# A change to a kernel

A Trainium2 kernel in Tile. Each change is traced through the code before it is run; then its result is given, and at the end why.

## The inputs

From the reference program:

~~~python
D_MODEL = 2048
BATCH = 1
SEQ = 256
DEPTH = 2
D_MIX = D_MODEL
A_HEADS = 4
A_HEAD_DIM = 128
A_QK_HALF = A_HEAD_DIM // 2
D_A = A_HEADS * A_HEAD_DIM
B_HEADS = 8
B_HEAD_DIM = 128
D_B = B_HEADS * B_HEAD_DIM
DILATED_PATTERNS = ((128, 1), (512, 4), (2048, 16))
D_C = D_MIX - D_A - D_B
CONV_WIDTH = 31
BLOCK = 128
N_BUCKETS = 32
MAX_DISTANCE = 2048
N_ATTN_HEADS = A_HEADS + B_HEADS
ALPHA = (2 * DEPTH) ** 0.25
BETA = (8 * DEPTH) ** -0.25
EPS = 1e-5
IN_SIZES = (D_A, D_A, D_A, D_A,
            D_B, D_B, D_B, D_B,
            D_C, D_C, D_C)
D_IN = sum(IN_SIZES)
IN_OFFSETS = [int(o) for o in np.cumsum(IN_SIZES)[:-1]]
kernel_name = "hymba_diff_dilated_conformer_deepnorm"
_drawn_inputs = setup_inputs
def setup_inputs(seed: int = 0) -> dict:
    key = jax.random.key(seed)
    ks = jax.random.split(key, 14)
    nrm = jax.random.normal
    return {
        "x": nrm(ks[0], (BATCH, SEQ, D_MODEL), jnp.float32),
        "w_in": nrm(ks[1], (DEPTH, D_MODEL, D_IN), jnp.float32) * D_MODEL ** -0.5,
        "diff_lambda": 0.1 * nrm(ks[2], (DEPTH, 4, A_QK_HALF), jnp.float32),
        "diff_head_gain": 1.0 + 0.02 * nrm(ks[3], (DEPTH, A_HEAD_DIM), jnp.float32),
        "conv_dw": nrm(ks[4], (DEPTH, CONV_WIDTH, D_C), jnp.float32) * CONV_WIDTH ** -0.5,
        "conv_b": 0.02 * nrm(ks[5], (DEPTH, D_C), jnp.float32),
        "conv_ln_g": 1.0 + 0.02 * nrm(ks[6], (DEPTH, D_C), jnp.float32),
        "conv_ln_b": 0.02 * nrm(ks[7], (DEPTH, D_C), jnp.float32),
        "conv_pw": nrm(ks[8], (DEPTH, D_C, D_C), jnp.float32) * D_C ** -0.5,
        "w_out": nrm(ks[9], (DEPTH, D_MIX, D_MODEL), jnp.float32) * (D_MIX ** -0.5 * BETA),
        "ln_g": 1.0 + 0.02 * nrm(ks[10], (DEPTH, D_MODEL), jnp.float32),
        "ln_b": 0.02 * nrm(ks[11], (DEPTH, D_MODEL), jnp.float32),
        "rel_bias": 0.5 * nrm(ks[12], (N_BUCKETS, N_ATTN_HEADS), jnp.float32),
    }
def setup_inputs(seed=0):
    import zlib
    import numpy as np
    out = dict(_drawn_inputs(seed))
    spreads = {}
    factors = {'diff_lambda': 2.93,
     'diff_head_gain': 32.122,
     'conv_b': 8.0,
     'conv_ln_g': 29.133,
     'conv_ln_b': 30.773}
    for name, (base, spread) in spreads.items():
        noise = np.random.default_rng([zlib.crc32(name.encode()), seed]).standard_normal(out[name].shape)
        drawn = base * np.exp(spread * noise) if base else spread * noise
        out[name] = __import__('jax').numpy.asarray(drawn.astype(out[name].dtype))
    for name, factor in factors.items():
        out[name] = (out[name] * factor).astype(out[name].dtype)
    return out
~~~

## The kernel

This version passes the check below.

~~~python
import math
from collections import deque
from contextlib import ExitStack
import concourse.bass as bass
import concourse.tile as tile
from concourse import mybir
from concourse._compat import with_exitstack
F32 = mybir.dt.float32
F32R = mybir.dt.float32r
AF = mybir.ActivationFunctionType
OP = mybir.AluOpType
AX = mybir.AxisListType
D = 2048
S = 256
DEPTH = 2
KT = D // 128
AH, BH = 4, 8
HD = 128
CW = 31
DC = 512
D_IN = 7680
NH = AH + BH
NB = 32
EPS = 1e-5
ALPHA = (2 * DEPTH) ** 0.25
LAM_INIT = [0.8 - 0.6 * math.exp(-0.3 * i) for i in range(DEPTH)]
OFF = dict(aq=0, ak=512, av=1024, ag=1536, bq=2048, bk=3072, bv=4096, bg=5120, cu=6144, cglu=6656, cg=7168)
NEG = -1e30
NREV = 384
N_RAW = 5
N_HI = 6
N_U4 = 9
SLACK = 1
N_WARM = 12
@with_exitstack
def kernel_body(
    ctx: ExitStack,
    tc: tile.TileContext,
    x: bass.AP,
    xt: bass.AP,
    w_in: bass.AP,
    w_out: bass.AP,
    conv_pw: bass.AP,
    chan: bass.AP,
    diff_lambda: bass.AP,
    ln_g: bass.AP,
    ln_b: bass.AP,
    rel_bias: bass.AP,
    onehot: bass.AP,
    rowmask: bass.AP,
    ident_in: bass.AP,
    out: bass.AP,
):
    nc = tc.nc
    const = ctx.enter_context(tc.tile_pool(name="const", bufs=1))
    wp = ctx.enter_context(tc.tile_pool(name="wp", bufs=1))
    big = ctx.enter_context(tc.tile_pool(name="big", bufs=1))
    work = ctx.enter_context(tc.tile_pool(name="work", bufs=1))
    dram = ctx.enter_context(tc.tile_pool(name="dram", bufs=1, space=bass.MemoryType.DRAM))
    psum = ctx.enter_context(tc.tile_pool(name="psum", bufs=1, space=bass.MemoryType.PSUM))
    ctx.enter_context(tc.manual_schedule())
    def acc_tile():
        return psum.tile([128, 4, 256], F32, tag="acc", name="acc", bufs=2)
    def aux_tile():
        return psum.tile([128, 512], F32, tag="aux", name="aux", bufs=4)
    def u4(name, dt=F32):
        return work.tile([128, 1024], dt, tag="u4", name=name, bufs=N_U4)
    def v4(t, n):
        return t.rearrange("p (a b) -> p a b", a=n)
    xx = big.tile([128, KT, 2, S], F32R, name="xx")
    xh, xl = xx[:, :, 0, :], xx[:, :, 1, :]
    yh = big.tile([128, KT, S], F32R, name="yh")
    yl = big.tile([128, KT, S], F32R, name="yl")
    bias = big.tile([128, NH, S], F32, name="bias")
    hpad = big.tile([128, 4, CW - 1 + S], F32, name="hpad")
    x_mid = dram.tile([S, D], F32, name="x_mid")
    rev_d = dram.tile([NH, NREV], F32, name="rev_d")
    ident = const.tile([128, 128], F32, name="ident")
    ones = const.tile([128, 128], F32, name="ones")
    chp = const.tile([128, DEPTH, 4 * (CW + 3) + 1], F32, name="chp")
    gain = const.tile([128, DEPTH], F32, name="gain")
    cwh = const.tile([128, DEPTH, 4 * CW], F32, name="cwh")
    lam = const.tile([128, DEPTH], F32, name="lam")
    mhalf = const.tile([128, 2], F32, name="mhalf")
    epst = const.tile([128, 1], F32, name="epst")
    groups = []
    class Stream:
        def __init__(self):
            self.nd = self.ns = self.rel = 0
            self.raw, self.hi, self.lo = {}, {}, {}
        def pump(self, slack=SLACK, limit=None):
            n = 0
            while self.ns < len(groups) and self.ns < self.rel + N_HI - slack:
                if limit is not None and n >= limit:
                    break
                self.dma(self.ns + 1)
                self.split()
                n += 1
            self.dma(self.ns + N_RAW - 1)
        def dma(self, upto):
            while self.nd < min(upto, len(groups)):
                src, shp = groups[self.nd]
                t = self.raw[self.nd] = wp.tile([128] + shp, F32, tag="raw", name="wraw", bufs=N_RAW)
                nc.sync.dma_start(out=t, in_=src)
                self.nd += 1
        def dma_part(self, g, i, eng):
            src, shp = groups[g]
            if i == 0:
                self.raw[g] = wp.tile([128] + shp, F32, tag="raw", name="wraw", bufs=N_RAW)
            eng.dma_start(out=self.raw[g][:, i], in_=src[:, i])
            self.nd = g + i
        def tiles(self, g):
            shp = groups[g][1]
            self.hi[g] = wp.tile([128] + shp, F32R, tag="hi", name="whi", bufs=N_HI)
            self.lo[g] = wp.tile([128] + shp, F32R, tag="lo", name="wlo", bufs=N_HI)
        def split_part(self, g, i):
            if i == 0:
                self.tiles(g)
            r, h, l = self.raw[g][:, i], self.hi[g][:, i], self.lo[g][:, i]
            nc.scalar.copy(h, r)
            if i == 1:
                self.raw.pop(g)
                self.ns = g + 1
            return lambda: nc.vector.tensor_tensor(l, r, h.bitcast(F32), OP.subtract)
        def split(self):
            g = self.ns
            r = self.raw.pop(g)
            self.tiles(g)
            h, l = self.hi[g], self.lo[g]
            nc.scalar.copy(h, r)
            nc.vector.tensor_tensor(l, r, h.bitcast(F32), OP.subtract)
            self.ns += 1
        def get(self, g):
            while self.ns <= g:
                self.dma(self.ns + 1)
                self.split()
            return self.hi[g], self.lo[g]
        def done(self, g):
            self.hi.pop(g)
            self.lo.pop(g)
            self.rel = g + 1
    st = Stream()
    def add_groups(src, c0, ncols, korder, kper):
        ids = []
        for i in range(0, len(korder), kper):
            k0 = korder[i]
            ap = src[k0 * 128:(k0 + kper) * 128, c0:c0 + ncols].rearrange("(k p) c -> p k c", p=128)
            ids.append(len(groups))
            groups.append((ap, [kper, ncols]))
        return ids
    KALL = list(range(KT))
    KOUT0 = [0, 1, 2, 3, 12, 13, 14, 15, 4, 5, 6, 7, 8, 9, 10, 11]
    plan = []
    for l in range(DEPTH):
        p = {}
        w = w_in[l]
        if l == 0:
            p["av"] = add_groups(w, OFF["av"], 512, KALL, 2)
        else:
            p["av0"] = add_groups(w, OFF["av"], 256, KALL, 4)
            p["av1"] = add_groups(w, OFF["av"] + 256, 256, KALL, 4)
        for c, o in (("cglu", 0), ("cu", 0), ("ag", 0), ("aq", 0), ("ak", 0),
                     ("bv", 0), ("bg", 0), ("bq", 0), ("bk", 0),
                     ("bv", 512), ("bg", 512), ("bq", 512), ("bk", 512), ("cg", 0)):
            if c == "bv":
                p[c, o // 512] = add_groups(w, OFF[c] + o, 512, KALL, 2)
            else:
                p[c, o // 512] = [add_groups(w, OFF[c] + o + 256 * j, 256, KALL, 4) for j in range(2)]
        p["pw"] = add_groups(conv_pw[l], 0, 512, list(range(4)), 2)
        for n in range(3):
            p["o", n] = add_groups(w_out[l], n * 512, 512, KOUT0 if n == 0 else KALL, 2)
        p["o3a"] = add_groups(w_out[l], 1536, 256, KALL, 4)
        p["o3b"] = add_groups(w_out[l], 1792, 256, KALL, 4)
        plan.append(p)
    ticks = deque()
    def tick():
        if ticks:
            for f in ticks.popleft():
                f()
    def at(i, f):
        while len(ticks) <= i:
            ticks.append([])
        ticks[i].append(f)
    def flush():
        while ticks:
            tick()
    def mm3(o, ah, al, bh, bl, start, stop, skip=False):
        nc.tensor.matmul(out=o, lhsT=ah, rhs=bh, start=start, stop=False, skip_group_check=skip)
        nc.tensor.matmul(out=o, lhsT=ah, rhs=bl, start=False, stop=False, skip_group_check=skip)
        nc.tensor.matmul(out=o, lhsT=al, rhs=bh, start=False, stop=stop, skip_group_check=skip)
    def half_w(ids, m2, nk=KT):
        acc = acc_tile().rearrange("p (b i) s -> p b i s", b=2)
        kper = nk // len(ids)
        for i, g in enumerate(ids):
            wh, wl = st.get(g)
            steps = [(kk, b) for kk in range(kper) for b in range(2)]
            for kk, b in steps:
                nc.tensor.matmul(out=acc[:, b], lhsT=wh[:, kk, b * 128:(b + 1) * 128], rhs=m2[:, i * kper + kk],
                                 start=i == kk == 0, stop=False, skip_group_check=True)
            tick()
            for kk, b in steps:
                nc.tensor.matmul(out=acc[:, b, 1], lhsT=wl[:, kk, b * 128:(b + 1) * 128],
                                 rhs=m2[:, i * kper + kk, 0], start=False,
                                 stop=i == len(ids) - 1 and kk == kper - 1, skip_group_check=True)
            st.done(g)
            tick()
            st.pump()
        return acc
    def chunk_w(ids, mh, ml, nk=KT):
        acc = acc_tile()
        k = 0
        for g in ids:
            wh, wl = st.get(g)
            for kk in range(nk // len(ids)):
                for b in range(4):
                    cs = slice(b * 128, (b + 1) * 128)
                    mm3(acc[:, b, :], wh[:, kk, cs], wl[:, kk, cs], mh[:, k, :], ml[:, k, :],
                        k == 0 and b % 2 == 0, k == nk - 1, skip=True)
                k += 1
                tick()
            st.done(g)
            st.pump()
        return acc
    def chunk_x(ids, mh, ml, korder, n=512, late=0):
        acc = acc_tile().rearrange("p (t a) b -> p t (a b)", t=2)
        i = 0
        for g in ids:
            wh, wl = st.get(g)
            for kk in range(KT // len(ids)):
                k = korder[i]
                if i < late:
                    for a, b in ((mh, wh), (ml, wh), (mh, wl)):
                        for t in range(2):
                            nc.tensor.matmul(out=acc[:, t, 0:n], lhsT=a[:, k, t * 128:(t + 1) * 128],
                                             rhs=b[:, kk, :], start=i == 0 and a is mh and b is wh, stop=False)
                else:
                    for t in range(2):
                        ts = slice(t * 128, (t + 1) * 128)
                        mm3(acc[:, t, 0:n], mh[:, k, ts], ml[:, k, ts], wh[:, kk, :], wl[:, kk, :],
                            i == 0, i == KT - 1)
                i += 1
                tick()
            st.done(g)
            st.pump()
        return acc
    def half_steps(ids, mh, ml, t, o, gi):
        ts = slice(t * 128, (t + 1) * 128)
        wh, wl = st.get(ids[gi])
        for i, (m, w) in enumerate(((mh, wh), (mh, wl), (ml, wh))):
            for kk in range(4):
                nc.tensor.matmul(out=o, lhsT=m[:, gi * 4 + kk, ts], rhs=w[:, kk, :],
                                 start=(gi == 0 and i == 0 and kk == 0), stop=(gi == 3 and i == 2 and kk == 3))
    def stage_y(kt, y):
        nc.scalar.copy(yh[:, kt, :], y)
        nc.vector.tensor_tensor(yl[:, kt, :], y, yh[:, kt, :].bitcast(F32), OP.subtract)
    def ytile():
        return work.tile([128, S], F32, tag="y", name="y", bufs=2)
    def b_head(h, q, k, v, g, t0):
        j = h % 4
        d = {}
        bh = AH + h
        def s0():
            p = d["ps"] = aux_tile()
            nc.tensor.matmul(out=p[:, 0:128], lhsT=q[:, j, 0:128], rhs=k[:, j, 0:128], start=True, stop=True)
            nc.tensor.matmul(out=p[:, 128:384], lhsT=q[:, j, 128:256], rhs=k[:, j, :], start=True, stop=True)
        def s1():
            s = d["s"] = work.tile([128, 768], F32, tag="s", name="s", bufs=3)
            m = d["m"] = work.tile([128, 16], F32, tag="st", name="st", bufs=4)
            p = d.pop("ps")
            nc.vector.tensor_tensor_reduce(s[:, 0:128], p[:, 0:128], bias[:, bh, 128:256], 1.0, -3e38,
                                           OP.add, OP.max, m[:, 0:1])
            nc.vector.tensor_tensor_reduce(s[:, 128:384], p[:, 128:384], bias[:, bh, :], 1.0, -3e38,
                                           OP.add, OP.max, m[:, 1:2])
            nc.vector.tensor_scalar(m[:, 2:4], m[:, 0:2], -1.0, None, OP.mult)
        def s2():
            s, m = d["s"], d["m"]
            nc.scalar.activation(s[:, 0:128], s[:, 0:128], AF.Exp, bias=m[:, 2:3], accum_out=m[:, 4:5])
            nc.scalar.activation(s[:, 128:384], s[:, 128:384], AF.Exp, bias=m[:, 3:4], accum_out=m[:, 5:6])
        def s3():
            s, m = d["s"], d["m"]
            nc.vector.reciprocal(m[:, 6:8], m[:, 4:6])
            nc.vector.tensor_scalar(s[:, 0:128], s[:, 0:128], m[:, 6:7], None, OP.mult)
            nc.vector.tensor_scalar(s[:, 128:384], s[:, 128:384], m[:, 7:8], None, OP.mult)
        def s4():
            s = d.pop("s")
            p = d["pt"] = aux_tile()
            for i in range(3):
                nc.tensor.transpose(p[:, i * 128:(i + 1) * 128], s[:, i * 128:(i + 1) * 128], ident)
        def s5():
            pt = d["pts"] = work.tile([128, 384], F32, tag="pt", name="pt", bufs=2)
            nc.scalar.copy(pt, d.pop("pt")[:, 0:384])
        def s6():
            pt = d.pop("pts")
            o = d["o"] = aux_tile()
            hs = slice(j * 128, (j + 1) * 128)
            nc.tensor.matmul(out=o[:, 0:256], lhsT=v[:, 0, hs], rhs=pt[:, 0:256], start=True, stop=False)
            nc.tensor.matmul(out=o[:, 128:256], lhsT=v[:, 1, hs], rhs=pt[:, 256:384], start=False, stop=True)
        def s7():
            y = d["y"] = ytile()
            nc.vector.scalar_tensor_tensor(y, d.pop("o")[:, 0:256], 0.5, g[:, j, :], OP.mult, OP.mult)
        def s8():
            stage_y(4 + h, d.pop("y"))
        for i, f in zip((0, 1, 3, 4, 6, 7, 9, 10, 12), (s0, s1, s2, s3, s4, s5, s6, s7, s8)):
            at(t0 + i, f)
    def a_head(l, h, q, k, v, g, t0):
        d = {}
        def s0():
            d["p"] = [aux_tile(), aux_tile()]
            for o, ts, n in ((0, slice(0, 128), 128), (128, slice(128, 256), 256)):
                for c in range(2):
                    cs = slice(64 * c, 64 * c + 64)
                    nc.tensor.matmul(out=d["p"][c][:, o:o + n], lhsT=q[cs, h, ts], rhs=k[cs, h, 0:n],
                                     start=True, stop=True)
        def s1():
            s = d["s"] = work.tile([128, 768], F32, tag="s", name="s", bufs=3)
            m = d["m"] = work.tile([128, 32], F32, tag="sa", name="sa", bufs=3)
            for c in range(2):
                nc.vector.tensor_tensor_reduce(s[:, c * 128:(c + 1) * 128], d["p"][c][:, 0:128],
                                               bias[:, h, 128:256], 1.0, -3e38, OP.add, OP.max, m[:, c:c + 1])
        def s2():
            s, m = d["s"], d["m"]
            p = d.pop("p")
            for c in range(2):
                nc.vector.tensor_tensor_reduce(s[:, 256 + c * 256:512 + c * 256], p[c][:, 128:384],
                                               bias[:, h, :], 1.0, -3e38, OP.add, OP.max, m[:, 2 + c:3 + c])
            nc.vector.tensor_scalar(m[:, 4:8], m[:, 0:4], -1.0, None, OP.mult)
        def ex(c):
            s, m = d["s"], d["m"]
            sl = slice(c * 128, (c + 1) * 128) if c < 2 else slice((c - 1) * 256, c * 256)
            nc.scalar.activation(s[:, sl], s[:, sl], AF.Exp, bias=m[:, 4 + c:5 + c], accum_out=m[:, 8 + c:9 + c])
        def s3():
            ex(0)
            ex(1)
        def s4():
            ex(2)
            ex(3)
        def s5():
            s, m = d["s"], d["m"]
            nc.vector.reciprocal(m[:, 12:16], m[:, 8:12])
            nc.vector.tensor_scalar(m[:, 16:20], m[:, 12:16], lam[:, l:l + 1], None, OP.mult)
            nc.vector.tensor_scalar(s[:, 128:256], s[:, 128:256], m[:, 17:18], None, OP.mult)
            nc.vector.tensor_scalar(s[:, 512:768], s[:, 512:768], m[:, 19:20], None, OP.mult)
        def s6():
            s, m = d["s"], d["m"]
            nc.vector.scalar_tensor_tensor(s[:, 0:128], s[:, 0:128], m[:, 12:13], s[:, 128:256],
                                           OP.mult, OP.subtract)
            nc.vector.scalar_tensor_tensor(s[:, 256:512], s[:, 256:512], m[:, 14:15], s[:, 512:768],
                                           OP.mult, OP.subtract)
        def s7():
            s = d.pop("s")
            p = d["pt"] = aux_tile()
            for i, o in enumerate((0, 256, 384)):
                nc.tensor.transpose(p[:, i * 128:(i + 1) * 128], s[:, o:o + 128], ident)
        def s8():
            pt = d["pts"] = work.tile([128, 384], F32, tag="pt", name="pt", bufs=2)
            nc.scalar.copy(pt, d.pop("pt")[:, 0:384])
        def s9():
            pt = d.pop("pts")
            o = d["o"] = aux_tile()
            hs = slice(h * 128, (h + 1) * 128)
            nc.tensor.matmul(out=o[:, 0:128], lhsT=pt[:, 0:128], rhs=v[:, 0, hs], start=True, stop=True)
            nc.tensor.matmul(out=o[:, 128:256], lhsT=pt[:, 128:256], rhs=v[:, 0, hs], start=True, stop=False)
            nc.tensor.matmul(out=o[:, 128:256], lhsT=pt[:, 256:384], rhs=v[:, 1, hs], start=False, stop=True)
        def s10():
            m, o = d["m"], d["o"]
            y = d["y"] = ytile()
            for t in range(2):
                nc.scalar.activation(y[:, t * 128:(t + 1) * 128], o[:, t * 128:(t + 1) * 128], AF.Square,
                                     accum_out=m[:, 20 + t:21 + t])
            nc.vector.tensor_scalar(m[:, 22:24], m[:, 20:22], 1.0 / HD, EPS, OP.mult, OP.add)
            nc.gpsimd.tensor_tensor(m[:, 24:26], m[:, 22:24], mhalf[:, 0:2], OP.pow)
        def s11():
            m, o, y = d["m"], d.pop("o"), d["y"]
            for t in range(2):
                nc.scalar.activation(y[:, t * 128:(t + 1) * 128], o[:, t * 128:(t + 1) * 128], AF.Copy,
                                     scale=m[:, 24 + t:25 + t])
        def s12():
            y = d.pop("y")
            p = d["yt"] = aux_tile()
            for t in range(2):
                nc.tensor.transpose(p[:, t * 128:(t + 1) * 128], y[:, t * 128:(t + 1) * 128], ident)
        def s13():
            y = d["y"] = ytile()
            nc.vector.scalar_tensor_tensor(y, d.pop("yt")[:, 0:256], gain[:, l:l + 1], g[:, h, :],
                                           OP.mult, OP.mult)
        def s14():
            stage_y(h, d.pop("y"))
        for i, f in zip((0, 1, 2, 4, 5, 7, 8, 10, 11, 13, 14, 16, 18, 19, 20),
                        (s0, s1, s2, s3, s4, s5, s6, s7, s8, s9, s10, s11, s12, s13, s14)):
            at(t0 + i, f)
    def whole(z, acc, scale=None):
        if scale is None:
            nc.scalar.copy(z, acc[:, :, 1])
            nc.vector.tensor_tensor(z, acc[:, :, 0], z, OP.add)
        else:
            nc.scalar.activation(z, acc[:, :, 1], AF.Copy, scale=scale)
            nc.vector.scalar_tensor_tensor(z, acc[:, :, 0], scale, z, OP.mult, OP.add)
    def gate(ids, m2, name):
        tv = v4(u4(name), 4)
        for j in range(2):
            z = tv[:, 2 * j:2 * j + 2, :]
            whole(z, half_w(ids[j], m2))
            d = {}
            def s0(z=z, d=d):
                d["t"] = work.tile([128, 768], F32, tag="s", name="s", bufs=3)[:, 0:512].rearrange(
                    "p (b s) -> p b s", b=2)
                nc.scalar.activation(d["t"], z, AF.Tanh, scale=0.5)
            def s1(z=z, d=d):
                nc.vector.scalar_tensor_tensor(z, d["t"], 1.0, z, OP.add, OP.mult)
            at(1, s0)
            at(2, s1)
        return tv
    def evac(ids, m2, name, scale=None):
        tv = v4(u4(name), 4)
        for j in range(2):
            whole(tv[:, 2 * j:2 * j + 2, :], half_w(ids[j], m2), scale)
        return tv
    def evac_v(acc, name):
        t = v4(u4(name), 2)
        nc.scalar.copy(t, acc)
        return t
    def conv_start(l, P):
        tg = v4(u4("tg"), 4)
        for j in range(2):
            z = tg[:, 2 * j:2 * j + 2, :]
            whole(z, half_w(P["cglu", 0][j], xx))
            nc.scalar.activation(z, z, AF.Tanh, scale=0.5)
        for j in range(2):
            z = hpad[:, 2 * j:2 * j + 2, CW - 1:]
            whole(z, half_w(P["cu", 0][j], xx))
            nc.vector.scalar_tensor_tensor(z, tg[:, 2 * j:2 * j + 2, :], 1.0, z, OP.add, OP.mult)
    def conv_taps(l, d):
        fs = []
        d["acc"] = v4(u4("cacc"), 4)
        def tap(b, j):
            a = d["acc"][:, b, :]
            h = hpad[:, b, j:j + S]
            w = cwh[:, l, b * CW + j:b * CW + j + 1]
            if j == 0:
                nc.vector.tensor_scalar(a, h, w, chp[:, l, 4 * CW + b:4 * CW + b + 1], OP.mult, OP.add)
            else:
                nc.vector.scalar_tensor_tensor(a, h, w, a, OP.mult, OP.add)
        for b in range(4):
            for j in range(CW):
                fs.append(lambda b=b, j=j: tap(b, j))
        return fs
    def conv_tail(l, d, t0):
        def s0():
            cs = d["cs"] = ytile()
            nc.vector.tensor_reduce(cs, d["acc"].rearrange("p b t -> p t b"), axis=AX.X, op=OP.add)
        def s1():
            p = d["mu"] = aux_tile()
            nc.tensor.matmul(out=p[:, 0:256], lhsT=ones, rhs=d.pop("cs"), start=True, stop=True)
        def s2():
            a = d["acc"]
            nc.vector.tensor_tensor(a, a, d.pop("mu")[:, None, 0:256].to_broadcast([128, 4, S]), OP.subtract)
        def s3():
            t = d["sq"] = v4(u4("csq"), 4)
            nc.scalar.activation(t, d["acc"], AF.Square)
        def s4():
            cs = d["cs"] = ytile()
            nc.vector.tensor_reduce(cs, d.pop("sq").rearrange("p b t -> p t b"), axis=AX.X, op=OP.add)
        def s5():
            p = d["var"] = aux_tile()
            cs = d.pop("cs")
            for t in range(2):
                nc.tensor.matmul(out=p[:, t:t + 1], lhsT=cs[:, t * 128:(t + 1) * 128], rhs=ones[:, 0:1],
                                 start=True, stop=True)
        def s6():
            m = d["m"] = work.tile([128, 16], F32, tag="st", name="st", bufs=4)
            nc.vector.tensor_scalar(m[:, 0:2], d.pop("var")[:, 0:2], EPS, None, OP.add)
            nc.gpsimd.tensor_tensor(m[:, 2:4], m[:, 0:2], mhalf, OP.pow)
        def s7a():
            p = d["r"] = aux_tile()
            m = d.pop("m")
            for t in range(2):
                nc.tensor.transpose(p[:, t * 128:(t + 1) * 128], m[:, 2 + t:3 + t].to_broadcast([128, 128]), ident)
        def s7():
            a = d["acc"]
            nc.vector.tensor_tensor(a, a, d.pop("r")[:, None, 0:256].to_broadcast([128, 4, S]), OP.mult)
        def s8():
            a = d["acc"]
            o = 4 * CW
            for b in range(4):
                nc.scalar.activation(a[:, b, :], a[:, b, :], AF.Identity, scale=chp[:, l, o + 4 + b:o + 5 + b],
                                     bias=chp[:, l, o + 8 + b:o + 9 + b])
        def s9():
            t = d["t"] = v4(u4("ct"), 4)
            nc.scalar.activation(t, d["acc"], AF.Tanh, scale=0.5)
        def s10():
            t = d["t"]
            nc.vector.scalar_tensor_tensor(t, t, 1.0, d.pop("acc"), OP.add, OP.mult)
        def s11():
            t = d.pop("t")
            hh = d["hh"] = v4(u4("hh", F32R), 4)
            hl = d["hl"] = v4(u4("hl", F32R), 4)
            nc.scalar.copy(hh, t)
            nc.vector.tensor_tensor(hl, t, hh.bitcast(F32), OP.subtract)
        for i, f in zip((0, 2, 3, 4, 5, 7, 8, 11, 12, 13, 14, 15, 16),
                        (s0, s1, s2, s3, s4, s5, s6, s7a, s7, s8, s9, s10, s11)):
            at(t0 + i, f)
    class Norm:
        def __init__(self, l):
            self.l = l
            self.r, self.gb = [], []
            self.bn = [work.tile([128, 8, 6], F32, tag=f"bn{t}", name="bn", bufs=1) for t in range(2)]
            self.m = [work.tile([128, 8], F32, tag=f"mv{t}", name="mv", bufs=1) for t in range(2)]
            self.src = x if l == 0 else x_mid
        def load(self, n):
            r = v4(u4("rt"), 2)
            self.r.append(r)
            nc.gpsimd.dma_start(out=r, in_=self.src[:, n * 512:(n + 1) * 512].rearrange("(t p) c -> p t c", p=128))
        def load_gb(self):
            for n in range(4):
                t = v4(u4("gb"), 2)
                self.gb.append(t)
                for i, a in enumerate((ln_g, ln_b)):
                    nc.gpsimd.dma_start(out=t[:, i, :], in_=bass.AP(tensor=a.tensor,
                                                                    offset=a.offset + self.l * D + n * 512,
                                                                    ap=[[0, 128], [1, 512]]))
        def add(self, t, h, ps):
            r = self.r[h // 2][:, t, (h % 2) * 256:(h % 2 + 1) * 256]
            nc.vector.scalar_tensor_tensor(r, r, ALPHA, ps, OP.mult, OP.add)
            nc.vector.bn_stats(self.bn[t][:, h, :], r)
        def aggr(self, t):
            m = self.m[t]
            nc.vector.bn_aggr(m[:, 0:2], self.bn[t])
            nc.vector.tensor_scalar(m[:, 2:3], m[:, 1:2], EPS, None, OP.add)
        def rstd(self, t):
            m = self.m[t]
            nc.gpsimd.tensor_tensor(m[:, 3:4], m[:, 2:3], mhalf[:, 0:1], OP.pow)
        def center(self, t, n):
            r = self.r[n][:, t, :]
            nc.vector.scalar_tensor_tensor(r, r, self.m[t][:, 0:1], self.gb[n][:, 0, :], OP.subtract, OP.mult)
        def scale(self, t, n):
            r = self.r[n][:, t, :]
            nc.scalar.activation(r, r, AF.Copy, scale=self.m[t][:, 3:4])
        def shift(self, t, n):
            r = self.r[n][:, t, :]
            nc.gpsimd.tensor_tensor(r, r, self.gb[n][:, 1, :], OP.add)
        def scale_shift(self, t, n):
            r = self.r[n][:, t, :]
            nc.vector.scalar_tensor_tensor(r, r, self.m[t][:, 3:4], self.gb[n][:, 1, :], OP.mult, OP.add)
        def store(self, eng, dst, t, n):
            eng.dma_start(out=dst[t * 128:(t + 1) * 128, n * 512:(n + 1) * 512], in_=self.r[n][:, t, :])
        def spread(self, t):
            m = self.m[t]
            nc.vector.bn_aggr(m[:, 0:2], self.bn[t])
            nc.scalar.activation(m[:, 5:6], m[:, 1:2], AF.Sqrt, bias=epst)
        def invert(self, t):
            m = self.m[t]
            nc.vector.reciprocal(m[:, 3:4], m[:, 5:6])
        def prepare(self):
            nc.scalar.activation(self.m[0][:, 5:6], epst, AF.Sqrt)
            self.gbrow = [stile(), stile()]
            for n in range(2):
                for i, a in enumerate((ln_g, ln_b)):
                    nc.gpsimd.dma_start(out=self.gbrow[n][i:i + 1, 0:512],
                                        in_=bass.AP(tensor=a.tensor, offset=a.offset + self.l * D + n * 512,
                                                    ap=[[0, 1], [1, 512]]))
                r = self.r[n][:, 1, :]
                nc.vector.tensor_tensor(r, r, self.gb[n][:, 0, :], OP.mult)
        def turn(self, t, n):
            p = self.p = getattr(self, "p", {})
            p[t, n] = aux_tile()
            for i in range(4):
                nc.tensor.transpose(p[t, n][:, i * 128:(i + 1) * 128], self.r[n][:, t, i * 128:(i + 1) * 128], ident)
        def split_hi(self, t, n):
            nc.scalar.copy(xh[:, n * 4:(n + 1) * 4, t * 128:(t + 1) * 128], v4(self.p[t, n], 4))
        def split_lo(self, t, n):
            sl = (slice(None), slice(n * 4, (n + 1) * 4), slice(t * 128, (t + 1) * 128))
            nc.vector.tensor_tensor(xl[sl], v4(self.p.pop((t, n)), 4), xh[sl].bitcast(F32), OP.subtract)
    xr = [v4(u4("xr"), 4) for i in range(4)]
    z = work.tile([128, 512], mybir.dt.bfloat16, tag="pt", name="z", bufs=2)
    nc.vector.memset(z, 0.0)
    wps = aux_tile()
    for i in range(N_WARM):
        nc.tensor.matmul(out=wps[:, 0:256], lhsT=z[:, 0:128], rhs=z[:, 0:256], start=True, stop=True)
    xparts = [(i, i + 1) for i in range(4)] + [(2 * i, 2 * i + 2) for i in range(2, 8)]
    for i, (a, b) in enumerate(xparts):
        nc.sync.dma_start(out=xr[a // 4][:, a % 4:a % 4 + b - a, :], in_=xt[:, a:b, :])
        if i < 4:
            st.dma_part(i // 2, i % 2, nc.sync if i else nc.scalar)
        else:
            st.dma(min(i - 1, N_RAW))
    def stile():
        return work.tile([128, 768], F32, tag="s", name="s", bufs=3)
    ohs, rm, dl = stile(), stile(), stile()
    nd = DEPTH * 4 * 64
    def load_small():
        nc.sync.dma_start(out=ohs[0:NB, 0:NREV], in_=onehot)
        nc.sync.dma_start(out=ohs[0:NB, NREV:NREV + NH], in_=rel_bias)
        nc.sync.dma_start(out=rm[0:NH, 0:NREV], in_=rowmask)
        nc.sync.dma_start(out=ident, in_=ident_in[0])
        nc.sync.dma_start(out=dl[:, 0:nd], in_=bass.AP(tensor=diff_lambda.tensor, offset=diff_lambda.offset,
                                                       ap=[[0, 128], [1, nd]]))
        nc.sync.dma_start(out=chp, in_=chan)
    nc.gpsimd.memset(ones, 1.0 / DC)
    nc.gpsimd.memset(mhalf, -0.5)
    nc.gpsimd.memset(epst, EPS)
    nc.gpsimd.memset(hpad[:, :, 0:CW - 1], 0.0)
    for i, (a, b) in enumerate(xparts):
        xs = xr[a // 4][:, a % 4:a % 4 + b - a, :]
        nc.scalar.copy(xh[:, a:b, :], xs)
        low = st.split_part(i // 2, i % 2) if i < 4 else None
        nc.vector.tensor_tensor(xl[:, a:b, :], xs, xh[:, a:b, :].bitcast(F32), OP.subtract)
        if low:
            low()
        else:
            st.pump(limit=1)
    st.pump()
    flips = []
    def setup_bias():
        p = aux_tile()
        nc.tensor.matmul(out=p[0:NH, 0:NREV], lhsT=ohs[0:NB, NREV:NREV + NH], rhs=ohs[0:NB, 0:NREV],
                         start=True, stop=True)
        r2 = stile()
        nc.vector.tensor_tensor(r2[0:NH, NREV - 1::-1], p[0:NH, 0:NREV], rm[0:NH, 0:NREV], OP.add)
        nc.gpsimd.dma_start(out=rev_d, in_=r2[0:NH, 0:NREV])
        for i in range(3):
            t = v4(u4("flip"), 4)
            flips.append(t)
            nc.gpsimd.dma_start(out=t, in_=bass.AP(tensor=rev_d.tensor, offset=rev_d.offset + 4 * i * NREV + 1,
                                                   ap=[[1, 128], [NREV, 4], [1, S]]))
    def setup_turn(i):
        for h in range(4):
            nc.vector.tensor_copy(bias[:, 4 * i + h, :], flips[i][:, h, S - 1::-1])
    def setup_small():
        dv = dl[:, 0:nd].rearrange("p (l a b d) -> p l a b d", l=DEPTH, a=2, b=2)
        pr = ytile()
        nc.vector.tensor_tensor(pr.rearrange("p (l a d) -> p l a d", l=DEPTH, a=2), dv[:, :, :, 0, :],
                                dv[:, :, :, 1, :], OP.mult)
        m = work.tile([128, 16], F32, tag="st", name="st", bufs=4)
        nc.vector.tensor_reduce(m[:, 0:4], pr.rearrange("p (a d) -> p a d", d=64), axis=AX.X, op=OP.add)
        nc.scalar.activation(m[:, 4:8], m[:, 0:4], AF.Exp)
        o = 4 * (CW + 3)
        for l in range(DEPTH):
            nc.vector.tensor_tensor(m[:, 8 + l:9 + l], m[:, 4 + 2 * l:5 + 2 * l], m[:, 5 + 2 * l:6 + 2 * l],
                                    OP.subtract)
            nc.vector.tensor_scalar(lam[:, l:l + 1], m[:, 8 + l:9 + l], LAM_INIT[l], None, OP.add)
            nc.vector.tensor_scalar(gain[:, l:l + 1], chp[:, l, o:o + 1], 1.0 - LAM_INIT[l], 0.5,
                                    OP.mult, OP.mult)
            nc.vector.tensor_scalar(cwh[:, l, :], chp[:, l, 0:4 * CW], 0.5, None, OP.mult)
    at(9, load_small)
    at(18, setup_bias)
    at(21, setup_small)
    for i in range(3):
        at(31 + 4 * i, lambda i=i: setup_turn(i))
    def enter(N, step):
        def norm(t, *ns):
            for n in ns:
                N.scale(t, n)
                N.shift(t, n)
        def split(t, n):
            N.split_hi(t, n)
            N.split_lo(t, n)
        N.aggr(0)
        N.rstd(0)
        N.center(0, 0)
        N.center(0, 1)
        st.pump(slack=0, limit=1)
        norm(0, 0, 1)
        N.center(0, 2)
        N.center(0, 3)
        norm(0, 2)
        N.turn(0, 0)
        N.split_hi(0, 0)
        norm(0, 3)
        N.turn(0, 1)
        N.split_hi(0, 1)
        N.add(1, 7, N.o3[1])
        N.split_lo(0, 0)
        N.split_lo(0, 1)
        N.aggr(1)
        N.rstd(1)
        step(0, 0)
        N.turn(0, 2)
        N.center(1, 0)
        norm(1, 0)
        split(0, 2)
        N.center(1, 1)
        st.pump(slack=0, limit=1)
        step(0, 1)
        N.turn(0, 3)
        norm(1, 1)
        split(0, 3)
        N.center(1, 2)
        N.center(1, 3)
        norm(1, 2, 3)
        step(0, 2)
        N.turn(1, 0)
        split(1, 0)
        step(0, 3)
        for gi in range(4):
            if gi < 3:
                N.turn(1, gi + 1)
                split(1, gi + 1)
            if gi == 0:
                st.pump(slack=0, limit=1)
            step(1, gi)
    def finish(N, ps):
        N.spread(0)
        N.center(0, 0)
        N.center(0, 1)
        N.invert(0)
        N.center(0, 2)
        N.center(0, 3)
        for n in range(3):
            N.scale(0, n)
            N.shift(0, n)
            N.store(nc.sync, out, 0, n)
        N.scale_shift(0, 3)
        N.store(nc.sync, out, 0, 3)
        p = [aux_tile() for n in range(2)]
        for n in range(2):
            nc.tensor.matmul(out=p[n], lhsT=ident, rhs=N.r[n][:, 1, :], start=True, stop=False)
        N.add(1, 7, ps)
        N.spread(1)
        m = N.m[1]
        nc.vector.tensor_scalar(m[:, 4:5], m[:, 0:1], -1.0, None, OP.mult)
        q = aux_tile()
        nc.tensor.transpose(q[0:2, 0:128], m[:, 4:6], ident)
        qs = ytile()
        nc.scalar.copy(qs[0:2, 0:128], q[0:2, 0:128])
        for n in range(2):
            nc.tensor.matmul(out=p[n], lhsT=qs[0:2, 0:128], rhs=N.gbrow[n][0:2, 0:512], start=False, stop=True)
        N.center(1, 2)
        N.invert(1)
        N.scale_shift(1, 2)
        N.center(1, 3)
        N.scale_shift(1, 3)
        for n in range(2):
            nc.scalar.activation(N.r[n][:, 1, :], p[n], AF.Copy, scale=m[:, 3:4])
        for n in (2, 0, 3, 1):
            N.store(nc.sync, out, 1, n)
    prev = None
    for l in range(DEPTH):
        P = plan[l]
        if l == 0:
            av = evac_v(chunk_x(P["av"], xh, xl, KALL, late=4), "av")
        else:
            avt = v4(u4("av"), 2)
            ot = {}
            def step(t, gi):
                if gi == 0:
                    ot[t] = acc_tile()[:, 0, :]
                half_steps(P["av0"], xh, xl, t, ot[t], gi)
                if t:
                    st.done(P["av0"][gi])
                    st.pump()
                if gi == 3:
                    nc.scalar.copy(avt[:, t, 0:256], ot[t])
            enter(prev, step)
            for t in range(2):
                for n in range(4):
                    prev.store(nc.gpsimd, x_mid, t, n)
            acc = chunk_x(P["av1"], xh, xl, KALL, 256)
            nc.scalar.copy(avt[:, :, 256:512], acc[:, :, 0:256])
            av = avt
        conv_start(l, P)
        cd = {}
        taps = conv_taps(l, cd)
        flush()
        i = 0
        for f in taps[:48]:
            at(i, f)
            i += 1
        for j, f in enumerate(taps[48:]):
            at(48 + int(j * 116 / 76), f)
        conv_tail(l, cd, 166)
        ag = gate(P["ag", 0], xx, "ag")
        aq = evac(P["aq", 0], xx, "aq", 1.0 / 8.0)
        ak = evac(P["ak", 0], xx, "ak")
        for h in range(AH):
            a_head(l, h, aq, ak, av, ag, 1 + 15 * h)
        sB = float(HD) ** -0.5
        for c in range(2):
            bv = evac_v(chunk_x(P["bv", c], xh, xl, KALL), "bv")
            bg = gate(P["bg", c], xx, "bg")
            bq = evac(P["bq", c], xx, "bq", sB)
            bk = evac(P["bk", c], xx, "bk")
            for h in range(4):
                b_head(4 * c + h, bq, bk, bv, bg, 1 + (15 if c == 0 else 6) * h)
        cg = gate(P["cg", 0], xx, "cg")
        acc = chunk_w(P["pw"], cd["hh"], cd["hl"], nk=4)
        for b in range(4):
            y = ytile()
            nc.vector.scalar_tensor_tensor(y, acc[:, b, :], 0.25, cg[:, b, :], OP.mult, OP.mult)
            stage_y(12 + b, y)
        N = Norm(l)
        for n in range(3):
            N.load(n)
            acc = chunk_x(P["o", n], yh, yl, KOUT0 if n == 0 else KALL)
            if n == 0:
                flush()
            for h in range(2):
                for t in range(2):
                    N.add(t, 2 * n + h, acc[:, t, h * 256:(h + 1) * 256])
        N.load(3)
        N.load_gb()
        acc = chunk_x(P["o3a"], yh, yl, KALL, 256)
        for t in range(2):
            N.add(t, 6, acc[:, t, 0:256])
        if l == DEPTH - 1:
            N.prepare()
        o3 = [acc_tile()[:, 0, :], None]
        for gi in range(4):
            half_steps(P["o3b"], yh, yl, 0, o3[0], gi)
        st.pump(slack=0)
        N.add(0, 7, o3[0])
        o3[1] = acc_tile()[:, 0, :]
        for gi in range(4):
            half_steps(P["o3b"], yh, yl, 1, o3[1], gi)
            st.done(P["o3b"][gi])
        if l < DEPTH - 1:
            prev = N
            N.o3 = o3
        else:
            finish(N, o3[1])
def _bucket(d):
    import numpy as np
    df = np.maximum(d, 1).astype(np.float32)
    large = 16 + (np.log(df / np.float32(16)) / np.float32(math.log(2048 / 16)) * np.float32(16)).astype(np.int32)
    return np.where(d < 16, d, np.minimum(large, NB - 1))
def _shape_consts():
    import numpy as np
    dist = 255 - np.arange(NREV)
    ok = dist >= 0
    dc = np.clip(dist, 0, 255)
    oh = np.zeros((NB, NREV), np.float32)
    oh[_bucket(dc)[ok], np.arange(NREV)[ok]] = 1.0
    cnt = (dc <= 128).astype(np.int64) + (dc % 4 == 0) + (dc % 16 == 0)
    rows = np.zeros((NH, NREV), np.float32)
    rows[:AH] = np.where(ok, 0.0, NEG)
    rows[AH:] = np.where(ok & (cnt > 0), np.log(np.maximum(cnt, 1)), NEG)
    return oh, rows, np.stack([np.eye(128), np.eye(128)[::-1]]).astype(np.float32)
def kernel(**inputs):
    import numpy as _np
    import concourse.bacc as _bacc
    import concourse.tile as _tile
    from concourse import mybir as _mybir
    from concourse.bass_utils import run_bass_kernel_spmd as _run
    a = {k: _np.ascontiguousarray(v) for k, v in inputs.items()}
    x = a["x"].reshape(S, D)
    xt = _np.ascontiguousarray(x.T.reshape(KT, 128, S).transpose(1, 0, 2))
    def chans(v):
        return v.reshape(DEPTH, 4, 128).transpose(2, 0, 1)
    dw = a["conv_dw"].reshape(DEPTH, CW, 4, 128).transpose(3, 0, 2, 1).reshape(128, DEPTH, 4 * CW)
    chan = _np.concatenate([dw, chans(a["conv_b"]), chans(a["conv_ln_g"]), chans(a["conv_ln_b"]),
                            a["diff_head_gain"].T.reshape(128, DEPTH, 1)], axis=2)
    oh, rows, eye = _shape_consts()
    feed = dict(x=x, xt=xt, w_in=a["w_in"], w_out=a["w_out"], conv_pw=a["conv_pw"], chan=chan,
                diff_lambda=a["diff_lambda"], ln_g=a["ln_g"], ln_b=a["ln_b"], rel_bias=a["rel_bias"],
                onehot=oh, rowmask=rows, ident=eye)
    nc = _bacc.Bacc("TRN2", target_bir_lowering=False, num_devices=1)
    arrays, args = {}, []
    for name, v in feed.items():
        v = _np.ascontiguousarray(v)
        arrays[f"in_{name}_dram"] = v
        args.append(nc.dram_tensor(f"in_{name}_dram", v.shape, _mybir.dt.from_np(v.dtype), kind="ExternalInput").ap())
    args.append(nc.dram_tensor("out_0_dram", (S, D), F32, kind="ExternalOutput").ap())
    with _tile.TileContext(nc) as tc:
        kernel_body(tc, *args)
    r = _run(nc, [arrays], core_ids=[0])
    return r.results[0]["out_0_dram"].reshape(1, S, D)
~~~

## The check

Each version is built for the chip and then run in the instruction-level simulator with its race detector on. The run must end, and the outputs must be finite and agree with the reference within bounds. A version can fail by a data race, a semaphore race, a deadlock, NaN or inf, wrong values, a read of memory that it has not written, or a refusal by the build. The simulator fills memory that was never written with NaN and refuses most reads of bytes that still belong to an earlier tile. Tile gives a tile its slot at its first write; tiles of one tag take their slots in the order in which the code first writes them, while other ready work may be reordered; a deadlock over slots is found when the kernel is built.

## Change 1, to the kernel above

~~~diff
--- before.py
+++ after.py
@@ -86,11 +86,11 @@
     groups = []
     class Stream:
         def __init__(self):
-            self.nd = self.ns = self.rel = 0
-            self.raw, self.hi, self.lo = {}, {}, {}
+            self.nd = self.ns = 0
+            self.raw, self.hi, self.lo, self.home = {}, {}, {}, {}
         def pump(self, slack=SLACK, limit=None):
             n = 0
-            while self.ns < len(groups) and self.ns < self.rel + N_HI - slack:
+            while self.ns < len(groups) and (self.ns in self.home or self.used() < N_HI - slack):
                 if limit is not None and n >= limit:
                     break
                 self.dma(self.ns + 1)
@@ -109,8 +109,13 @@
                 self.raw[g] = wp.tile([128] + shp, F32, tag="raw", name="wraw", bufs=N_RAW)
             eng.dma_start(out=self.raw[g][:, i], in_=src[:, i])
             self.nd = g + i
+        def used(self):
+            return sum(g not in self.home for g in self.hi)
         def tiles(self, g):
             shp = groups[g][1]
+            if g in self.home:
+                self.hi[g], self.lo[g] = self.home[g]
+                return
             self.hi[g] = wp.tile([128] + shp, F32R, tag="hi", name="whi", bufs=N_HI)
             self.lo[g] = wp.tile([128] + shp, F32R, tag="lo", name="wlo", bufs=N_HI)
         def split_part(self, g, i):
@@ -138,7 +143,6 @@
         def done(self, g):
             self.hi.pop(g)
             self.lo.pop(g)
-            self.rel = g + 1
     st = Stream()
     def add_groups(src, c0, ncols, korder, kper):
         ids = []
@@ -169,8 +173,11 @@
         p["pw"] = add_groups(conv_pw[l], 0, 512, list(range(4)), 2)
         for n in range(3):
             p["o", n] = add_groups(w_out[l], n * 512, 512, KOUT0 if n == 0 else KALL, 2)
-        p["o3a"] = add_groups(w_out[l], 1536, 256, KALL, 4)
-        p["o3b"] = add_groups(w_out[l], 1792, 256, KALL, 4)
+        if l < DEPTH - 1:
+            p["o3a"] = add_groups(w_out[l], 1536, 256, KALL, 4)
+            p["o3b"] = add_groups(w_out[l], 1792, 256, KALL, 4)
+        else:
+            p["o3"] = add_groups(w_out[l], 1536, 512, KALL, 2)
         plan.append(p)
     ticks = deque()
     def tick():
@@ -250,6 +257,14 @@
             for kk in range(4):
                 nc.tensor.matmul(out=o, lhsT=m[:, gi * 4 + kk, ts], rhs=w[:, kk, :],
                                  start=(gi == 0 and i == 0 and kk == 0), stop=(gi == 3 and i == 2 and kk == 3))
+    def o_steps(g, t, o, cols):
+        ts = slice(t * 128, (t + 1) * 128)
+        k0 = 2 * (g - plan[-1]["o3"][0])
+        wh, wl = st.get(g)
+        for i, (m, w) in enumerate(((yh, wh), (yh, wl), (yl, wh))):
+            for kk in range(2):
+                nc.tensor.matmul(out=o, lhsT=m[:, k0 + kk, ts], rhs=w[:, kk, cols], start=k0 + kk + i == 0,
+                                 stop=k0 + kk == KT - 1 and i == 2)
     def stage_y(kt, y):
         nc.scalar.copy(yh[:, kt, :], y)
         nc.vector.tensor_tensor(yl[:, kt, :], y, yh[:, kt, :].bitcast(F32), OP.subtract)
@@ -698,19 +713,20 @@
             if gi == 0:
                 st.pump(slack=0, limit=1)
             step(1, gi)
+    def finish_first(N):
+        N.spread(0)
+        for n in range(4):
+            N.center(0, n)
+            if n == 0:
+                N.invert(0)
+        for n in range(4):
+            if n % 2:
+                N.scale_shift(0, n)
+            else:
+                N.scale(0, n)
+                N.shift(0, n)
+            N.store(nc.sync, out, 0, n)
     def finish(N, ps):
-        N.spread(0)
-        N.center(0, 0)
-        N.center(0, 1)
-        N.invert(0)
-        N.center(0, 2)
-        N.center(0, 3)
-        for n in range(3):
-            N.scale(0, n)
-            N.shift(0, n)
-            N.store(nc.sync, out, 0, n)
-        N.scale_shift(0, 3)
-        N.store(nc.sync, out, 0, 3)
         p = [aux_tile() for n in range(2)]
         for n in range(2):
             nc.tensor.matmul(out=p[n], lhsT=ident, rhs=N.r[n][:, 1, :], start=True, stop=False)
@@ -798,11 +814,31 @@
                     N.add(t, 2 * n + h, acc[:, t, h * 256:(h + 1) * 256])
         N.load(3)
         N.load_gb()
+        if l == DEPTH - 1:
+            flat = xx.rearrange("p k i s -> p (k i s)")
+            for i, g in enumerate(P["o3"][:4]):
+                st.home[g] = [flat[:, (2 * i + j) * 1024:(2 * i + j + 1) * 1024].rearrange("p (k c) -> p k c", k=2)
+                              for j in range(2)]
+        if l == DEPTH - 1:
+            o = acc_tile().rearrange("p (t a) b -> p t (a b)", t=2)
+            for g in P["o3"]:
+                o_steps(g, 0, o[:, 0, :], slice(0, 512))
+                st.pump()
+            for h in range(2):
+                N.add(0, 6 + h, o[:, 0, h * 256:(h + 1) * 256])
+            finish_first(N)
+            for h in range(2):
+                o = acc_tile()[:, 0, :]
+                for g in P["o3"]:
+                    o_steps(g, 1, o, slice(h * 256, (h + 1) * 256))
+                if h == 0:
+                    N.add(1, 6, o)
+                    N.prepare()
+            finish(N, o)
+            break
         acc = chunk_x(P["o3a"], yh, yl, KALL, 256)
         for t in range(2):
             N.add(t, 6, acc[:, t, 0:256])
-        if l == DEPTH - 1:
-            N.prepare()
         o3 = [acc_tile()[:, 0, :], None]
         for gi in range(4):
             half_steps(P["o3b"], yh, yl, 0, o3[0], gi)
@@ -812,11 +848,8 @@
         for gi in range(4):
             half_steps(P["o3b"], yh, yl, 1, o3[1], gi)
             st.done(P["o3b"][gi])
-        if l < DEPTH - 1:
-            prev = N
-            N.o3 = o3
-        else:
-            finish(N, o3[1])
+        prev = N
+        N.o3 = o3
 def _bucket(d):
     import numpy as np
     df = np.maximum(d, 1).astype(np.float32)
~~~

### Trace

1. The diff in order.
- `Stream.__init__`: `rel` goes, `home` arrives.
- `pump`: the bound becomes `self.ns in self.home or self.used() < N_HI - slack`.
- `used()`: counts keys of `hi` that are not in `home`.
- `tiles`: a home group takes views instead of tags "hi" and "lo".
- `done`: no longer sets `rel`.
- plan: layer 1 has `p["o3"]`, 8 groups of [2, 512], instead of `o3a` and `o3b`.
- `o_steps`: new matmuls over `yh`, `yl`, with no `done`.
- `finish`: its first half moves to `finish_first`.
- layer 1 tail: sets `st.home` for `P["o3"][:4]` over `xx`, makes a t=0 pass with pumps, then two t=1 passes, then `break`. `N.prepare` moves between the t=1 halves.
- layer 0 tail: `prev = N` and `N.o3 = o3` become unconditional.

2. Is the new bound equal to the old one while `home` is empty? The old test was ns < rel + 6 - slack. Groups are split in index order and done in index order, so len(hi) = ns - rel. In layer 0, `half_steps` for t=0 holds the four `o3b` groups undone, and `rel` stayed behind in the same way. `enter` calls `done` in the t=1 steps only, also in order. At start-up `split_part` leaves hi = {0, 1} and ns = 2 before the first pump, which gives 2 either way. The two bounds agree until `home` is filled.

3. Home geometry. `xx` is [128, 16, 2, 256], so its flattened row has 8192 elements. Blocks (2i+j) for i = 0..3 and j = 0..1 run 0..7, each 1024 wide, and the last ends at 8192. Each is viewed as [2, 512], F32R, matching the group shape. The last readers of `xx` are the layer 1 projections, before the output projection. The geometry holds.

4. When is `home` filled, relative to the splits of the o3 groups? The assignment is after `N.load_gb()`, hence after `chunk_x(P["o", 2], ...)`. That chunk ends each group with `st.done(g)` and `st.pump()`. Call the o3 groups G0..G7; they follow `P["o", 2]` directly in `groups`.
- First trip of that chunk: one group is done, hi falls from 5 to 4, and a pump adds one (o2's group 5).
- Middle trip, after the fourth done: hi holds o2's groups 4..7 and G0.
- Last trip, after the eighth done: hi = {G0, G1, G2, G3, G4} and ns points at G5.

All of these went through `tiles` while `home` was empty, so each took `wp.tile(... tag="hi" ... bufs=N_HI)` and its "lo" partner. Five of the six slots of each tag are live.

5. Does the later assignment move G0..G3 to `xx`? `home` is consulted only in `tiles`, `used` and the test on `self.ns`. `get(g)` runs `while self.ns <= g`; ns is already G5, so `get(G0)` returns the wp tiles stored in `hi`. The `xx` views are never written or read. Their bytes are therefore no hazard, but neither do they relieve the tags.

6. First trip of the t=0 loop: `o_steps(G0, ...)` reads the wp tiles of G0. Then `st.pump()`: hi = {G0..G4} and home = {G0..G3}, so `used()` returns 1 while five slots are really occupied.
- ns = G5: 1 < 5, split. The sixth "hi" and "lo" tiles take the last free slots.
- ns = G6: `used()` = 2 < 5, split. A seventh tile is requested under bufs=6.
- ns = G7: `used()` = 3 < 5, split. An eighth tile is requested.

The pump ends with ns = len(groups), all in the first trip.

7. Could the seventh tile get a slot? The oldest holder is G0. Its readers are the t=0 `o_steps(G0, 0, ...)`, just emitted, and `o_steps(g, 1, o, slice(h * 256, ...))` for h = 0 and h = 1, both later in the code. All use `st.get(g)`, which still holds the same tiles, since nothing calls `done` and nothing pops them. The slot of G0 frees only after the h = 1 read. G1..G5 are likewise read in the t=1 passes, so no other slot frees sooner.

8. Could the write of G6 simply be delayed past those reads? The t=0 pass reads G6 and G7 into `o[:, 0, :]`, and the t=1 h = 0 pass reads G6 before the h = 1 pass reads G0 for the last time. Those matmuls are in order on TensorE; the Trainium skill's TensorE page says MATMULs start and complete in program order, and only LDWEIGHTS is pulled ahead. So `nc.scalar.copy(h, r)` for G6 waits for G0's release, the release waits for G0's h = 1 matmul, and that waits behind matmuls that read G6. The wait closes on itself, independent of timing. The code also places the G6 copy ahead of those reads in program order, and `manual_schedule` offers no way out.

9. Does raw staging matter? G6's raw tile is one of five rotating slots, each freed by its split's two reads. The cycle does not pass through it.

10. Remaining places. The t=0 accumulator in `o_steps` is 512 fp32, exactly one bank; `start` holds only at k0 = kk = i = 0 and `stop` only at k = 15, i = 2. The t=1 halves use 256 columns in separate acc tiles; the third acc reuses the slot whose reader is `N.add(0, 7, ...)`, already emitted. `w[:, kk, cols]` stays inside 512.

11. `N.prepare` rewrites `m[0][:, 5:6]` after `invert(0)` has read it. It multiplies `r[n][:, 1, :]` for n = 0, 1, after their statistics and before `finish` reads them. `finish_first` works on t=0 rows only. These orders give the right arithmetic. Removing `prev = N` from its condition has no effect, as layer 1 leaves by `break`.

12. Weighing: one fault, certain on every schedule. Eight o3 groups must stay live together, G0..G3 were split into pool slots before `home` named them, and `used()` subtracts them anyway. Eight tiles are demanded of six slots per tag, with G0 still to be read. The forecast is a slot deadlock on tags "hi" and "lo", met when the kernel is built, before any value is computed.

Verdict before the run: it deadlocks (chance of passing: 4 in 100).

### Result

The version deadlocked.

~~~text
DeadlockException: Deadlock detected!
Tile whi_8235 (needed by I-8237, InstTensorCopy from kernel.py::135) is waiting for a slot of tag 'hi' of pool 'wp' (bufs=6); all of that tag's slots are held by whi_8126, whi_8144, whi_8162, whi_8180, whi_8198, whi_8231.
If the tiles on a line above must be live at the same time, raise bufs= for their tag or give some of them another tag.
  line 895, in kernel: with _tile.TileContext(nc) as tc:
~~~

## Trying a fix

Steps 4 to 8 found this fault. The six holders, `whi_8126` to `whi_8231`, are likely G0 to G5, and `whi_8235`, needed by I-8237, is likely G6. `home` must be filled before `P["o", 2]` pumps split G0; before `Norm(l)` suffices.

~~~diff
--- before.py
+++ after.py
@@ -804,4 +804,9 @@
             nc.vector.scalar_tensor_tensor(y, acc[:, b, :], 0.25, cg[:, b, :], OP.mult, OP.mult)
             stage_y(12 + b, y)
+        if l == DEPTH - 1:
+            flat = xx.rearrange("p k i s -> p (k i s)")
+            for i, g in enumerate(P["o3"][:4]):
+                st.home[g] = [flat[:, (2 * i + j) * 1024:(2 * i + j + 1) * 1024].rearrange("p (k c) -> p k c", k=2)
+                              for j in range(2)]
         N = Norm(l)
         for n in range(3):
@@ -815,9 +820,4 @@
         N.load(3)
         N.load_gb()
-        if l == DEPTH - 1:
-            flat = xx.rearrange("p k i s -> p (k i s)")
-            for i, g in enumerate(P["o3"][:4]):
-                st.home[g] = [flat[:, (2 * i + j) * 1024:(2 * i + j + 1) * 1024].rearrange("p (k c) -> p k c", k=2)
-                              for j in range(2)]
         if l == DEPTH - 1:
             o = acc_tile().rearrange("p (t a) b -> p t (a b)", t=2)
~~~

G0 to G3 now land in `xx`, whose last reader, the `cg` projection, precedes the output projections. Only G4 to G7 stay in the pool, and the pump never exceeds five of six slots. The new risk is the reuse of `xx` bytes, which tracked accesses should order, and a burst of four splits through five raw slots, whose waits depend on no later matmul. A fault in the tail that the deadlock hid remains possible but unlikely. Chance of passing: 90 in 100.

The patched version passed the check.

The run confirms that filling `home` before the `P["o", 2]` pumps removes the deadlock and that the values hold; the patched version was not run on a chip. It cures the fault and gives up no part of the change. "never exceeds five" holds for the pumps of the layer 1 tail but not for every pump: the ones with `slack=0`, in the layer 0 tail and in `enter`, allow six. The slot names were matched to groups by a guess marked likely. The block could also stand right after `plan` is built.

## Why change 1 failed

The rule comes from the message: tiles of a tag that must be live together may not outnumber its `bufs`. `tiles` consults `home` once, at the split, so a count that skips home groups is true only if `home` is filled before that. Before the change `rel` moved only in `done`, so every undone group counted against `N_HI`, and the layer 1 tail kept at most four groups undone between its passes.

On a chip. The build stops while the instructions are being ordered, so no program exists and nothing reaches a chip.

The trace in hindsight. The forecast of the trace was right, and steps 4 to 8 decided it. One clause of step 8, that `manual_schedule` offers no way out, rested on behaviour that is not printed. The order of MATMULs on TensorE, which step 8 also cites, concerns instructions already issued and does not by itself bind the order that the build chooses. The cycle stands without either: tag "acc" has `bufs=2`, so the h = 1 accumulator needs the slot of the t = 0 accumulator or of the h = 0 one, and either slot frees only after sums that read G6 are evacuated. The deadlock settles the doubt of step 7, whether a slot could free sooner. The trace named no second fault, and the patched version, which passed, showed none. Its pass also bears out step 3: the `xx` views, which the failing version never used, now hold G0 to G3.

To carry over. When a change redirects some prefetched tiles to other memory and drops them from the slot count, check that the redirection is registered before the prefetch reaches them; otherwise count the slots they really hold until their last read, and see that all the tiles that must be live together fit in `bufs`. Here an honest count alone would not have helped, because `get` splits a group whatever `used()` returns, and eight groups must stay live over six slots.
